# A change to a kernel

A Trainium2 kernel in raw Bass. Each change is traced through the code before it is run; then its result is given, and at the end why.

## The inputs

From the reference program:

~~~python
D_MODEL = 1024
BATCH = 1
SEQ = 256
DEPTH = 2
N_A = DEPTH // 2
N_B = DEPTH - N_A
POOL_WINDOWS = (2, 4, 8, 16)
POOL_GROUPS = len(POOL_WINDOWS)
GC = D_MODEL // POOL_GROUPS
N_HEADS = 16
HEAD_DIM = D_MODEL // N_HEADS
D_FF = 4 * D_MODEL
Q_BLOCK = 128
EPS = 1e-6
DEPTH_2 = 1
D_MIX = D_MODEL
D_CONV = D_MIX // 2
D_ATTN = D_MIX - D_CONV
CONV_WIDTH = 3
CONV_GROUPS = 8
HEAD_DIM_2 = 64
V_DIM = 2 * HEAD_DIM_2
N_HEADS_2 = D_ATTN // V_DIM
Q_WIDTH = N_HEADS_2 * 2 * HEAD_DIM_2
D_IN = 3 * D_CONV + 2 * Q_WIDTH + N_HEADS_2 * V_DIM
N_EXPERT_GROUPS = 4
EXPERTS_PER_GROUP = 8
TOP_K = 2
D_EXPERT = D_MODEL // 2
_drawn_inputs = setup_inputs
def setup_inputs(seed=0):
    out = dict(first_inputs(seed))
    for name, value in second_inputs(seed + 1).items():
        if name != "x":
            out[name + "_2"] = value
    return out
def setup_inputs(seed=0):
    import zlib
    import numpy as np
    out = dict(_drawn_inputs(seed))
    spreads = {}
    factors = {'attn_norm_g_2': 3.504,
     'conv_out_g_2': 12.953,
     'q_norm_g_2': 7.354,
     'k_norm_g_2': 8.0,
     'lambda_q1_2': 6.329,
     'lambda_k1_2': 5.414,
     'lambda_q2_2': 4.479,
     'lambda_k2_2': 8.0,
     'attn_subln_g_2': 8.0,
     'ffn_norm_g_2': 4.293}
    for name, (base, spread) in spreads.items():
        noise = np.random.default_rng([zlib.crc32(name.encode()), seed]).standard_normal(out[name].shape)
        drawn = base * np.exp(spread * noise) if base else spread * noise
        out[name] = __import__('jax').numpy.asarray(drawn.astype(out[name].dtype))
    for name, factor in factors.items():
        out[name] = (out[name] * factor).astype(out[name].dtype)
    return out
~~~

## The kernel

This version passes the check below. Parts that the changes do not touch are left out, as marked.

~~~python
from contextlib import ExitStack
import concourse.bass as bass
import numpy as np
from concourse import mybir
P = 128
D = 1024
T = 256
TT = T // P
KD = D // P
FF = 4096
COLS = 512
EPS = 1e-6
NEG = -1e30
HEADS, DH = 16, 64
# ... lines 15 to 20 left out
BATCH = P // SLOTS
GROUPS = NG * NE // BATCH
PASSES = T // SLOTS
RING = 4
# ... lines 25 to 32 left out
C_IDENT, C_NTRI, C_NONE, C_STRICT, C_CAUSAL, C_BEFORE, C_ONES, C_BLOCK, C_IOTA, C_RANK, C_END = (
# ... lines 34 to 36 left out
    row, col = i[:, None], i[None, :]
# ... lines 38 to 55 left out
S_GAINS, S_POOLG, S_QKG, S_CONVW, S_CONVG, S_SUBG, S_LAM, S_ROUTER, SMALL_END = (
# ... lines 57 to 72 left out
N_MLP = (1, 25)
N_KV = 17
N_WO = 23
N_IN = 41
N_WOUT = 47
N_MOE = 49
ROW_CHUNKS = {N_KV + 4, N_KV + 5, N_WO, N_WO + 1, N_IN + 2, N_WOUT, N_WOUT + 1}
PAIRS = RING // 2
# ... lines 81 to 86 stand in the diff
UNITS = TT * HEADS2
UNIT_STEP = {GATED + 3 * (u // 2) + u % 2: u for u in range(UNITS)}
# ... lines 89 to 108 left out
def build(nc, a, out):
    ctx = ExitStack()
    with ctx:
        def sem(name):
            return ctx.enter_context(nc.semaphore(name))
# ... lines 114 to 120 left out
        def sb(name, shape, dt=F32):
            return at(name, shape, region(4 * int(np.prod(shape[1:]))), dt)
        K = 1024
# ... lines 124 to 129 left out
        gains = packed[:, S_GAINS:S_POOLG].rearrange("p (g k) -> p g k", k=KD)
# ... lines 131 to 136 left out
        wr = packed[:, S_ROUTER:SMALL_END].rearrange("p (k e) -> p k e", k=KD)
        row = sb("row", [P, D])
# ... lines 139 to 150 stand in the diff
        small = sb("small", [P, 320])
        posm = sb("posm", [P, TT, NG * NE])
        comb = sb("comb", [P, TT, NG * NE])
# ... lines 154 to 158 left out
        w_hi = at("w_hi", [P, 4, 1024], w_base, F32R)
        w_lo = at("w_lo", [P, 4, 1024], w_base + 16 * K, F32R)
        mixT_hi = at("mixT_hi", [P, KD, T], w_base + 32 * K, F32R)
        mixT_lo = at("mixT_lo", [P, KD, T], w_base + 40 * K, F32R)
        hT_hi = at("hT_hi", [P, KD, T], w_base + 48 * K, F32R)
        hT_lo = at("hT_lo", [P, KD, T], w_base + 56 * K, F32R)
# ... lines 165 to 170 left out
        aT_hi = at("aT_hi", [P, 4, T], kqv + 8 * K, F32R)
        aT_lo = at("aT_lo", [P, 4, T], kqv + 12 * K, F32R)
        rT = at("rT", [P, 4, T], kqv + 16 * K)
        aT = at("aT", [P, 4, T], kqv + 20 * K)
        scratch = region(20 * K + 64)
        mg = at("mg", [P, TT, D], scratch)
# ... lines 177 to 186 left out
        ps = ctx.enter_context(nc.psum_tensor("ps", [P, 8, COLS], F32))
        acc = ps[:, 0:4, :].rearrange("p (t b) c -> p t (b c)", t=TT)
        def wk(b):
            return ps[:, 4 + b, :]
        ident = consts[:, C_IDENT:C_IDENT + P]
# ... lines 192 to 195 left out
        before = consts[:, C_BEFORE:C_BEFORE + P]
        ones = consts[:, C_ONES:C_ONES + P]
# ... lines 198 to 201 left out
        kT = kbuf[:, :].rearrange("p (k t) -> p k t", k=KD)
        qT = qbuf[:, :].rearrange("p (k t) -> p k t", k=KD)
# ... lines 204 to 214 left out
        o2 = h[:, :, 0:COLS]
        a2 = h[:, 0, COLS:D].rearrange("p (b t) -> p b t", b=2)
# ... lines 217 to 222 stand in the diff
        act_r = moe[:, 768:1280]
        act_s = moe[:, 1280:1792]
# ... lines 225 to 236 left out
        lo_ready = sem("lo_ready")
        quarters_used = sem("quarters_used")
        chunks_used = sem("chunks_used")
        row_loaded = sem("row_loaded")
        q_hi = sem("q_hi")
        q_lo = sem("q_lo")
# ... lines 243 to 252 left out
        dve_order = sem("dve_order")
        pe_order = sem("pe_order")
        x_ready = sem("x_ready")
# ... lines 256 to 261 stand in the diff
        hT_lo_ready = sem("hT_lo_ready")
        m_ready = sem("m_ready")
# ... lines 264 to 266 left out
        mg_ready = sem("mg_ready")
        r2_ready = sem("r2_ready")
        scaled = sem("scaled")
        relu_ready = sem("relu_ready")
        sq_hi = sem("sq_hi")
        sq_full = sem("sq_full")
        sq_ready = sem("sq_ready")
        proj_done = sem("proj_done")
        proj_taken = sem("proj_taken")
        v_taken = sem("v_taken")
# ... lines 277 to 283 left out
        oT_ready = sem("oT_ready")
# ... lines 285 to 347 left out
        def quarter(n, f):
            if n in ROW_CHUNKS:
                return slot(n)[:, 1024 * f:1024 * (f + 1)].rearrange("p (k w) -> p k w", k=KD)
            return slot(n).rearrange("p (k w) -> p k w", k=KD)[:, :, f * P:(f + 1) * P]
        def mlp_quarter(n, j, f):
            if j % 2:
                return slot(n)[:, 1024 * f:1024 * (f + 1)].rearrange("p (k w) -> p k w", k=KD)
            return slot(n).rearrange("p (k w) -> p k w", k=KD)[:, :, f * P:(f + 1) * P]
        def ahead_of(n, f):
            return n + (f + AHEAD) // 4, (f + AHEAD) % 4
# ... lines 358 to 477 left out
        def _(pe):
            mm = nc.tensor.matmul
            def mm3(out, lhs, rhs, start, stop, **kw):
                (a_hi, a_lo), (b_hi, b_lo) = lhs, rhs
                mm(out, a_hi, b_hi, start=start, stop=False, skip_group_check=True)
                mm(out, a_hi, b_lo, start=False, stop=False, skip_group_check=True)
                return mm(out, a_lo, b_hi, start=False, stop=stop, skip_group_check=True)
            def arrived(n):
                pe.wait_ge(slot_loaded[n % RING], 16 * (n // RING + 1))
            def split(n, f, i=0):
                pe.wait_ge(lo_ready, i * QI + (4 * (n - 1) + f + 1))
            def transposes(src, ready, count):
                for s in range(TT):
                    pe.wait_ge(ready, count - 1 + s)
                    for k in range(KD):
                        c = (k % 2) * T + s * P
# ... lines 494 to 504 stand in the diff
                for kk in range(2):
                    k = 2 * f + kk
                    for s in range(TT):
# ... lines 508 to 515 stand in the diff
                for k in (2 * b, 2 * b + 1):
                    for s in range(TT):
                        last = mm(wk(b)[:, (k % 2) * T + s * P:(k % 2) * T + T], h[:, s, k * P:(k + 1) * P],
# ... lines 519 to 524 left out
            for s in range(TT):
                for g in range(4):
                    for c in range(2):
                        last = mm(acc[:, s, 256 * g:256 * g + 256], yT[:, 2 * g + c, s * P:(s + 1) * P], pw[:, 2 * g + c, :],
                                  start=(c == 0), stop=(c == 1))
# ... lines 530 to 578 stand in the diff
                r, m = 64 * (i % 2), i // 2
                z = zbank(i)
                mm(z[:, 0:T], kT[r:r + 64, m, 0:P], qT[r:r + 64, m, :], start=True, stop=False, skip_group_check=True)
# ... lines 582 to 604 left out
            pe.wait_ge(v_taken, 4)
            for i in range(HEADS + 3):
# ... lines 607 to 610 left out
                if 2 <= i < HEADS + 2:
# ... lines 612 to 635 stand in the diff
                    mm(ps[:, 4, :], blockmean, sq2[:, 0:COLS], start=True, stop=True)
                    mm(ps[:, 5, :], blockmean, sq2[:, COLS:D], start=True, stop=True).then_inc(ms2_done, 1)
                elif i == 1:
                    pe.wait_ge(ms2_ready, 1)
                    mm(ps[:, 4, :], blockmean, sq2[:, 0:COLS], start=True, stop=True)
                    mm(ps[:, 5, :], blockmean, sq2[:, COLS:D], start=True, stop=True).then_inc(ms2_done, 1)
# ... lines 642 to 676 left out
            def turn_output(s):
                pe.wait_ge(o2n_ready, s + 1)
                pe.wait_ge(conv_gated, 4) if s == 0 else pe.wait_ge(ms2_ready, 6)
                for hd in range(4):
                    last = nc.tensor.transpose(ps[:, 4 + s, hd * P:(hd + 1) * P], o2[:, s, hd * VD:(hd + 1) * VD], ident)
                last.then_inc(o2T_done, 1)
# ... lines 683 to 698 stand in the diff
                    token_major([ps[:, 6 + s, :] for s in range(TT)], p - 8)
                elif p < OUT:
# ... lines 701 to 809 left out
        def _(act):
            order = Order(act, act_order)
            fn = nc.scalar.activation
            turns = [0]
            def sum_squares(src, s, scale=1.0):
                fn(h[:, s, :], src, ACT.Square, scale=scale, accum_out=ss[:, s:s + 1]).then_inc(ss_ready, 1)
            def rsqrt():
                act.wait_ge(ms_ready, turns[0] + 1)
                order(fn(lnv[:, :], ms[:, :], ACT.Ln))
                fn(r0[:, :], lnv[:, :], ACT.Exp, scale=-0.5).then_inc(r0_ready, 1)
                turns[0] += 1
            def pre_norm(x_count):
                for s in range(TT):
# ... lines 823 to 843 stand in the diff
                act.wait_ge(quarters_used, i * QI + (4 * n + f - 3))
                fn(w_hi[:, f, :].rearrange("p (k w) -> p k w", k=KD), src, ACT.Copy).then_inc(hi_ready, 1)
            def ahead(n, f):
                n, f = ahead_of(n, f)
                if n < N_MOE:
                    split(n, f, quarter(n, f))
            def ahead_step(p):
                p += AHEAD
                if p < STEPS:
                    n, f = step_quarter(p)
                    if f == 0:
                        act.wait_ge(slot_loaded[n % RING], 16 * (n // RING + 1))
                    act.wait_ge(quarters_used, 4 * N_IN + p - 3)
                    fn(w_hi[:, p % 4, :].rearrange("p (k w) -> p k w", k=KD), quarter(n, f), ACT.Copy).then_inc(hi_ready, 1)
# ... lines 858 to 867 left out
            for s in range(TT):
                act.wait_ge(scaled, s + 1)
                sum_squares(mg[:, s, :], s)
            rsqrt()
# ... lines 872 to 906 stand in the diff
            for i in range(HEADS + 4):
                if i < HEADS:
                    act.wait_ge(absz_ready, i + 1)
                    order(fn(att[:, 1, i % 3, :], att[:, 0, i % 3, :], ACT.Exp))
                    fn(att[:, 1, i % 3, :], att[:, 1, i % 3, :], ACT.Ln, bias=1.0).then_inc(log_ready, 1)
                if 2 <= i < HEADS + 2:
                    act.wait_ge(arg_done, i - 1)
                    fn(att[:, 3, (i - 2) % 3, :], ps[:, (i - 2) % 6, 0:384], ACT.Exp).then_inc(prob_ready, 1)
                if i >= 4 and i % 2 == 0:
                    m = (i - 4) // 2
# ... lines 917 to 928 stand in the diff
                return buf if i < 2 else buf[:, (i - 2) * T:(i - 1) * T]
            def wide_rsqrt(i):
                act.wait_ge(ms2_done, i + 1)
                src = ps[:, 4:6, :].rearrange("p b c -> p (b c)") if i < 2 else ps[:, 5, 0:T]
                fn(part(wms, i), src, ACT.Copy, bias=EPS).then_inc(ms2_ready, 1)
# ... lines 934 to 936 left out
            def squares(i):
                act.wait_ge(quarters_used, 4 * (N_IN + 1 + i))
                src = ps[:, 2 * i:2 * i + 2, :].rearrange("p b c -> p (b c)")
# ... lines 940 to 951 left out
            for p in range(STEPS):
                if p in UNIT_STEP:
# ... lines 954 to 956 left out
                    for c in range(2):
                        fn(e2[:, u % 2, c, 0:nk], ps[:, c, 0:nk], ACT.Exp, bias=st2[:, u % 2, c:c + 1],
                           accum_out=st2[:, u % 2, 2 + c:3 + c]).then_inc(e2_ready, 1)
                if p - 2 in UNIT_STEP:
# ... lines 961 to 963 left out
                    fn(a2T[:, u % 2, 0:nk], ps[:, 2, 0:nk], ACT.Copy).then_inc(a2T_ready, 1)
                if p == OUT + 1:
# ... lines 966 to 972 stand in the diff
                    act.wait_ge(quarters_used, 4 * N_IN + GATED)
                    for s in range(TT):
                        fn(v2[:, s, :], ps[:, 6 + s, :], ACT.Copy).then_inc(v2_ready, 1)
                if GATED < p <= OUT:
                    r, f = (p - 1 - GATED) % 3, (p - 1 - GATED) // 3
                    if r == 0:
                        act.wait_ge(quarters_used, 4 * N_IN + p)
# ... lines 980 to 1035 left out
        def _(dve):
# ... lines 1037 to 1040 left out
            def rsqrt():
                i = turns[0]
                dve.wait_ge(ss_ready, 2 * i + 2)
                ve.tensor_scalar(ms[:, :], ss[:, :], 1.0 / D, EPS, ALU.mult, ALU.add).then_inc(ms_ready, 1)
                dve.wait_ge(r0_ready, i + 1)
                order(ve.tensor_tensor(r1[:, :], r0[:, :], r0[:, :], ALU.mult))
                order(ve.scalar_tensor_tensor(r1[:, :], r1[:, :], -0.5, ms[:, :], ALU.mult, ALU.mult))
                order(ve.scalar_tensor_tensor(rstd[:, :], r1[:, :], 1.5, r0[:, :], ALU.add, ALU.mult))
                turns[0] += 1
            def normalise():
                rsqrt()
                for s in range(TT):
                    ve.tensor_scalar(h[:, s, :], x[:, s, :], rstd[:, s:s + 1], None, ALU.mult).then_inc(h_ready, 1)
            def add_to_x():
                rsqrt()
                for s in range(TT):
                    ve.scalar_tensor_tensor(x[:, s, :], mg[:, s, :], rstd[:, s:s + 1], x[:, s, :], ALU.mult, ALU.add)\
# ... lines 1058 to 1084 stand in the diff
                                 w_hi[:, f, :].rearrange("p (k w) -> p k w", k=KD).bitcast(F32), ALU.subtract).then_inc(lo_ready, 1)
            def ahead(n, f):
                n, f = ahead_of(n, f)
                if n < N_MOE:
                    split(n, f, quarter(n, f))
            def ahead_step(p):
                p += AHEAD
                if p < STEPS:
                    n, f = step_quarter(p)
                    dve.wait_ge(hi_ready, 4 * (N_IN - 1) + p + 1)
                    ve.tensor_tensor(w_lo[:, p % 4, :].rearrange("p (k w) -> p k w", k=KD), quarter(n, f),
                                     w_hi[:, p % 4, :].rearrange("p (k w) -> p k w", k=KD).bitcast(F32), ALU.subtract)\
                      .then_inc(lo_ready, 1)
# ... lines 1098 to 1109 left out
            for s in range(TT):
                dve.wait_ge(quarters_used, 2 * s + 2)
                ve.tensor_tensor(mg[:, s, :], acc[:, s, :], scale_row[:, :], ALU.mult).then_inc(scaled, 1)
            for s in range(TT):
                dve.wait_ge(ss_ready, 2 * turns[0] + s + 1)
# ... lines 1115 to 1151 stand in the diff
                    order(ve.tensor_scalar(att[:, 2, i % 3, :], ps[:, i % 6, 0:384], 0.0, None, ALU.max))
                    ve.scalar_tensor_tensor(att[:, 0, i % 3, :], att[:, 2, i % 3, :], -2.0, ps[:, i % 6, 0:384],
                                            ALU.mult, ALU.add).then_inc(absz_ready, 1)
                if 1 <= i <= HEADS:
                    dve.wait_ge(log_ready, i)
                    ve.tensor_tensor(att[:, 2, (i - 1) % 3, :], att[:, 2, (i - 1) % 3, :], att[:, 1, (i - 1) % 3, :],
                                     ALU.add).then_inc(lp_ready, 1)
                if i >= 4 and i % 2 == 0:
                    m = (i - 4) // 2
                    dve.wait_ge(oT_hi, m + 1)
# ... lines 1162 to 1173 stand in the diff
            order(ve.tensor_scalar(qg8[:, :], qkg[:, 0:1], DH ** -0.5, None, ALU.mult))
            order(ve.tensor_scalar(subg[:, :], subg[:, :], 1.0 - LAM_INIT, None, ALU.mult))
# ... lines 1176 to 1228 left out
            for p in range(STEPS):
                if p in UNIT_STEP:
                    u = UNIT_STEP[p]
                    dve.wait_ge(s2_done, u + 1)
                    ve.tensor_reduce(st2[:, u % 2, 0:2], ps[:, 0:2, 0:(u // 4 + 1) * P], AX.X, ALU.max,
# ... lines 1234 to 1240 stand in the diff
                    conv_input((p - GATED) // 3, p)
                if p in UNIT_STEP:
# ... lines 1243 to 1404 left out
~~~

## The check

Each version is built for the chip and then run in the instruction-level simulator with its race detector on. The run must end, and the outputs must be finite and agree with the reference within bounds. A version can fail by a data race, a semaphore race, a deadlock, NaN or inf, wrong values, a read of memory that it has not written, or a refusal by the build. The simulator fills memory that was never written with NaN and refuses most reads of bytes that still belong to an earlier tile.

## Change 1, to the kernel above

~~~diff
--- before.py
+++ after.py
@@ -81,6 +81,7 @@
 PAIR_ITERS = FF // COLS // PAIRS
 QI = 4 * RING
 AHEAD = 2
+HALVES = (8, 9, 17)
 GATED = 12
 OUT = 24
 STEPS = 32
@@ -139,12 +140,15 @@
         qg8 = sb("qg8", [P, 1])
         lam = sb("lam", [P, 8])
         ss = sb("ss", [P, 2])
+        ss4 = sb("ss4", [P, 4])
         ms = sb("ms", [P, 2])
         lnv = sb("lnv", [P, 2])
         r0 = sb("r0", [P, 2])
         r1 = sb("r1", [P, 2])
         rstd = sb("rstd", [P, 2])
         rstd2 = sb("rstd2", [P, 2])
+        rstd2s = sb("rstd2s", [P, 2])
+        rows = sb("rows", [P, T])
         st2 = sb("st2", [P, 2, 8])
         inv_sum = sb("inv_sum", [P, UNITS])
         sub = sb("sub", [P, 6, 8])
@@ -217,6 +221,7 @@
         a2T = h[:, 1, COLS:D].rearrange("p (b t) -> p b t", b=2)
         xrT = kbuf[:, :].rearrange("p (k t) -> p k t", k=KD)
         lgT = qbuf[0:NG + NG * NE, 0:T]
+        diag = small[:, 0:T].rearrange("p (s t) -> p s t", s=TT)
         G = moe[:, 0:256].rearrange("p (s c) -> p s c", s=TT)
         Gw = moe[:, 256:512].rearrange("p (s c) -> p s c", s=TT)
         S = moe[:, 512:768]
@@ -256,6 +261,16 @@
         ss_ready = sem("ss_ready")
         ms_ready = sem("ms_ready")
         r0_ready = sem("r0_ready")
+        half_done = sem("half_done")
+        post_squares = sem("post_squares")
+        post_ms = sem("post_ms")
+        post_r0 = sem("post_r0")
+        pre_squares = sem("pre_squares")
+        pre_ms = sem("pre_ms")
+        pre_r0 = sem("pre_r0")
+        diag_ready = sem("diag_ready")
+        rows_done = sem("rows_done")
+        rows_ready = sem("rows_ready")
         h_ready = sem("h_ready")
         hT_banks = sem("hT_banks")
         hT_hi_ready = sem("hT_hi_ready")
@@ -494,11 +509,25 @@
                         last = nc.tensor.transpose(wk(k // 2)[:, c:c + P], src[:, s, k:D:KD], ident)
                         if s == 1 and k % 2:
                             last.then_inc(hT_banks, 1)
-            def channel_major(out, b, ops, ready=None):
+            def turn_half(src, s, ready, count, bank):
+                pe.wait_ge(ready, count)
+                for k in range(KD):
+                    last = nc.tensor.transpose(ps[:, bank + k // 4, (k % 4) * P:(k % 4 + 1) * P], src[:, s, k:D:KD], ident)
+                    if k % 4 == 3:
+                        last.then_inc(hT_banks, 1)
+            def channel_half(out, b, s, turn, fresh=True):
+                w = [q[:, b, :].rearrange("p (k w) -> p k w", k=KD) for q in (w_hi, w_lo)]
+                t = slice(s * P, (s + 1) * P)
+                for k in range(KD):
+                    if k % 4 == 0:
+                        pe.wait_ge(hT_lo_ready, 4 * turn + 2 * s + k // 4 + 1)
+                    last = mm3(out[:, t], [q[:, k, :] for q in w], [q[:, k, t] for q in (hT_hi, hT_lo)],
+                               s == 0 and k == 0 and fresh, s == 1 and k == KD - 1)
+                if s == 1:
+                    last.then_inc(quarters_used, 1)
+            def channel_major(out, b, ops):
                 w = [q[:, b, :].rearrange("p (k w) -> p k w", k=KD) for q in (w_hi, w_lo)]
                 for k in range(KD):
-                    if ready is not None:
-                        ready(k)
                     last = mm3(out, [q[:, k, :] for q in w], [q[:, k, :] for q in ops], k == 0, k == KD - 1)
                 last.then_inc(quarters_used, 1)
             def token_major(outs, f):
@@ -508,8 +537,6 @@
                         last = mm3(outs[s], [q[:, k, s * P:(s + 1) * P] for q in (hT_hi, hT_lo)],
                                    [q[:, f, kk * COLS:(kk + 1) * COLS] for q in (w_hi, w_lo)], k == 0, k == KD - 1)
                 last.then_inc(quarters_used, 1)
-            def hT_tile(turn):
-                return lambda k: pe.wait_ge(hT_lo_ready, 4 * turn + k // 2 + 1) if k % 2 == 0 else None
             pe.wait_ge(poolm_loaded, 16)
             pe.wait_ge(h_ready, 2)
             for b in range(4):
@@ -530,49 +557,81 @@
                     if g % 2:
                         last.then_inc(quarters_used, 1)
             def mlp(layer, turn, x_count):
+                n0 = N_MLP[layer]
+                def up(j, i):
+                    for f in range(4):
+                        split(n0 + 2 * j, f, i)
+                        channel_major(wk(f)[:, 0:T], f, (hT_hi, hT_lo))
+                def down(j, i):
+                    for s in range(TT):
+                        for f in range(4):
+                            if s == 0:
+                                split(n0 + 2 * j + 1, f, i)
+                                pe.wait_ge(sq_ready, i * (4 * PAIRS) + (32 * layer + 4 * j + f + 1))
+                            for half in range(2):
+                                last = mm3(acc[:, s, half * COLS:(half + 1) * COLS],
+                                           [q[:, f, s * P:(s + 1) * P] for q in (aT_hi, aT_lo)],
+                                           [q[:, f, half * COLS:(half + 1) * COLS] for q in (w_hi, w_lo)], False, False)
+                            if s == 1:
+                                last.then_inc(quarters_used, 1)
+                            elif f == 3:
+                                last.then_inc(half_done, 1)
+                turn_half(x, 0, x_ready, x_count - 1, 0)
+                if layer == 0:
+                    turn_half(x, 1, x_ready, x_count, 2)
+                for s in range(TT):
+                    for f in range(4):
+                        if s == 0:
+                            split(n0, f)
+                        channel_half(wk(f), f, s, turn)
+                        if s == 0 and f == 2 and layer:
+                            turn_half(x, 1, x_ready, x_count, 2)
                 for s in range(TT):
                     for half in range(2):
                         mm(acc[:, s, half * COLS:(half + 1) * COLS], zero_t[:, 0:P], zero_t[:, 0:COLS],
                            start=True, stop=True)
-                transposes(x, x_ready, x_count)
-                pe.wait_ge(hT_lo_ready, 4 * turn + 4)
-                n0 = N_MLP[layer]
-                with pe.Fori(0, PAIR_ITERS) as i:
-                    for j in range(PAIRS):
-                        n = n0 + 2 * j
-                        for f in range(4):
-                            split(n, f, i)
-                            channel_major(wk(f)[:, 0:T], f, (hT_hi, hT_lo))
-                        for f in range(4):
-                            split(n + 1, f, i)
-                            pe.wait_ge(sq_ready, i * (4 * PAIRS) + (32 * layer + 4 * j + f + 1))
-                            for s in range(TT):
-                                for half in range(2):
-                                    last = mm3(acc[:, s, half * COLS:(half + 1) * COLS],
-                                               [q[:, f, s * P:(s + 1) * P] for q in (aT_hi, aT_lo)],
-                                               [q[:, f, half * COLS:(half + 1) * COLS] for q in (w_hi, w_lo)], False, False)
-                            last.then_inc(quarters_used, 1)
+                with pe.Fori(0, PAIR_ITERS - 1) as i:
+                    down(0, i)
+                    up(1, i)
+                    down(1, i)
+                    up(0, i + 1)
+                down(0, PAIR_ITERS - 1)
+                up(1, PAIR_ITERS - 1)
+                down(1, PAIR_ITERS - 1)
             pe.wait_ge(scaled, 2)
             pe.wait_ge(zero_ready, 1)
             pe.wait_ge(consts_loaded, 16)
             mlp(0, 0, 2)
-            transposes(h, h_ready, 4)
-            for t in range(16):
+            turn_half(x, 0, x_ready, 3, 0)
+            for s in range(TT):
+                for f in range(4):
+                    if s == 0:
+                        split(N_KV, f)
+                    channel_half(wk(f), f, s, 1)
+                    if s == 0 and f == 2:
+                        turn_half(x, 1, x_ready, 4, 2)
+                    if s == 1 and f == 2:
+                        pe.wait_ge(diag_ready, 2)
+                        for c in range(TT):
+                            last = mm(wk(2)[:, T + c * P:T + (c + 1) * P], ones, diag[:, c, :], start=False, stop=True,
+                                      skip_group_check=True)
+                        last.then_inc(rows_done, 1)
+            for t in range(4, 16):
                 n, f = N_KV + t // 4, t % 4
-                if 4 <= t < 8 or t >= 12:
+                if t < 8 or t >= 12:
                     pe.wait_ge(proj_taken, t - 3)
                 split(n, f)
                 if t < 8:
-                    channel_major(ps[:, f, 0:T], f, (hT_hi, hT_lo), ready=hT_tile(1) if t == 0 else None)
+                    channel_major(wk(f)[:, 0:T], f, (hT_hi, hT_lo))
                 else:
                     if t == 8:
                         pe.wait_ge(q_lo, 4)
-                    channel_major(wk(f)[:, 0:T], f, (mixT_hi, mixT_lo))
+                    channel_major(ps[:, f, 0:T], f, (mixT_hi, mixT_lo))
             pe.wait_ge(proj_taken, 8)
             for i in range(2):
                 for f in range(4):
                     split(N_KV + 4 + i, f)
-                    token_major([acc[:, s, i * COLS:(i + 1) * COLS] for s in range(TT)], f)
+                    token_major([wk(2 * s + i) for s in range(TT)], f)
             def zbank(i):
                 return ps[:, i % 6, :]
             def scores(i):
@@ -612,24 +671,30 @@
                     args(i - 2)
                 if i >= 3:
                     weighted(i - 3)
-            def project(m):
-                for s in range(TT):
+            def project(m, tokens=range(TT)):
+                for s in tokens:
                     for half in range(2):
                         last = mm3(acc[:, s, half * COLS:(half + 1) * COLS],
                                    [q[:, m, s * P:(s + 1) * P] for q in (mixT_hi, mixT_lo)],
                                    [q[:, m % 4, half * COLS:(half + 1) * COLS] for q in (w_hi, w_lo)],
                                    m == 0, m == KD - 1)
-                last.then_inc(quarters_used, 1)
+                if 1 in tokens:
+                    last.then_inc(quarters_used, 1)
+                elif m == KD - 1:
+                    last.then_inc(half_done, 1)
             pe.wait_ge(prob_ready, HEADS)
-            for m in range(KD):
-                split(N_WO + m // 4, m % 4)
+            for m in range(4):
+                split(N_WO, m)
                 if m % 2 == 0:
                     pe.wait_ge(oT_ready, m + 2)
                 project(m)
-            pe.wait_ge(mg_ready, 4)
-            pe.wait_ge(ss_ready, 12)
+            pe.wait_ge(oT_ready, KD)
+            for s in range(TT):
+                for m in range(4, KD):
+                    if s == 0:
+                        split(N_WO + 1, m % 4)
+                    project(m, [s])
             mlp(1, 2, 6)
-            transposes(h, h_ready, 6)
             def mean_squares(i):
                 pe.wait_ge(sq2_ready, i + 1)
                 if i == 0:
@@ -683,16 +748,24 @@
             def bank_free(p):
                 r, f = (p - 2 - GATED) % 3, (p - 2 - GATED) // 3
                 return (xc_ready, cu_ready, conv_gated)[r], f + 1
-            for p in range(STEPS):
+            turn_half(h, 0, h_ready, 3, 4)
+            for s in range(TT):
+                for f in range(4):
+                    if s == 0:
+                        pe.wait_ge(lo_ready, 4 * (N_IN - 1) + f + 1)
+                    channel_half(ps[:, f // 2, f % 2 * T:f % 2 * T + T], f, s, 3, f % 2 == 0)
+                if s == 0:
+                    turn_half(h, 1, h_ready, 4, 6)
+            for p in range(4, STEPS):
                 if p in UNIT_STEP:
                     scores2(UNIT_STEP[p])
                 if p == OUT:
                     out2(UNITS - 1)
                     pe.wait_ge(cu_ready, 4)
-                pe.wait_ge(lo_ready, 4 * (N_IN - 1) + p + 1)
+                if p >= 4:
+                    pe.wait_ge(lo_ready, 4 * (N_IN - 1) + p + 1)
                 if p < 4:
-                    channel_major(ps[:, p // 2, (p % 2) * T:(p % 2) * T + T], p % 4, (hT_hi, hT_lo),
-                                  ready=hT_tile(3) if p == 0 else None)
+                    pass
                 elif p < 8:
                     channel_major(ps[:, p // 2, (p % 2) * T:(p % 2) * T + T], p % 4, (hT_hi, hT_lo))
                 elif p < GATED:
@@ -823,21 +896,35 @@
                     act.wait_ge(x_ready, x_count - 1 + s) if x_count else act.wait_ge(x_loaded, 16)
                     sum_squares(x[:, s, :], s)
                 rsqrt()
-            def post_norm(chunks, turn, pre_scale=None):
-                act.wait_ge(quarters_used, 4 * chunks)
-                for s in range(TT):
-                    if s == 1:
-                        act.wait_ge(mg_ready, 2 * turn - 1)
-                    sum_squares(acc[:, s, :], s, 1.0 if pre_scale is None else pre_scale[:, s:s + 1])
-                rsqrt()
-            def take_hT(turn, gain, dst, ready, again=False):
-                for b in range(4):
-                    act.wait_ge(hT_banks, 4 * turn + b + 1)
-                    if again:
-                        act.wait_ge(hT_lo_ready, 4 * turn + b + 1)
-                    for k in (2 * b, 2 * b + 1):
-                        last = fn(dst[:, k, :], wk(b)[:, (k % 2) * T:(k % 2) * T + T], ACT.Copy, scale=gains[:, gain, k:k + 1])
-                    last.then_inc(ready, 1)
+            def post_half(edge, chunks, s, scale):
+                if s == 0:
+                    act.wait_ge(half_done, HALVES[edge])
+                else:
+                    act.wait_ge(mg_ready, 4 * edge + 4)
+                for half in range(2):
+                    if s == 0 and half == 1:
+                        act.wait_ge(mg_ready, 4 * edge + 1)
+                    fn(h[:, s, half * COLS:(half + 1) * COLS], acc[:, s, half * COLS:(half + 1) * COLS], ACT.Square,
+                       scale=scale[:, s:s + 1] if scale is not None else 1.0 / 32,
+                       accum_out=ss4[:, 2 * s + half:2 * s + half + 1]).then_inc(post_squares, 1)
+            def post_rsqrt(edge, s):
+                act.wait_ge(post_ms, 2 * edge + s + 1)
+                order(fn(lnv[:, s:s + 1], ms[:, s:s + 1], ACT.Ln))
+                fn(r0[:, s:s + 1], lnv[:, s:s + 1], ACT.Exp, scale=-0.5).then_inc(post_r0, 1)
+            def pre_half(edge, s):
+                act.wait_ge(x_ready, 2 * edge + 3 + s)
+                fn(h[:, s, :], x[:, s, :], ACT.Square, scale=1.0 / 32, accum_out=ss[:, s:s + 1]).then_inc(pre_squares, 1)
+            def pre_rsqrt(edge, s):
+                act.wait_ge(pre_ms, 2 * edge + s + 1)
+                order(fn(lnv[:, s:s + 1], ms[:, s:s + 1], ACT.Ln))
+                fn(r0[:, s:s + 1], lnv[:, s:s + 1], ACT.Exp, scale=-0.5).then_inc(pre_r0, 1)
+            def take_half(turn, s, bank, gain):
+                for b in range(2):
+                    act.wait_ge(hT_banks, 4 * turn + 2 * s + b + 1)
+                    for k in range(4 * b, 4 * b + 4):
+                        last = fn(hT_hi[:, k, s * P:(s + 1) * P], ps[:, bank + b, (k % 4) * P:(k % 4 + 1) * P], ACT.Copy,
+                                  scale=gains[:, gain, k:k + 1])
+                    last.then_inc(hT_hi_ready, 1)
             def split(n, f, src, i=0):
                 if f == 0:
                     act.wait_ge(slot_loaded[n % RING], i * 16 + 16 * (n // RING + 1))
@@ -872,35 +959,70 @@
             act.wait_ge(consts_loaded, 16)
             fn(identr[:, :], ident, ACT.Copy).then_inc(maskr_ready, 1)
             fn(strictr[:, :], strict, ACT.Copy).then_inc(maskr_ready, 1)
-            def mlp(layer, turn, x_count):
-                take_hT(turn, 0 if layer == 0 else 3, hT_hi, hT_hi_ready)
-                pre_norm(x_count)
+            def edge_to_mlp(edge, chunks, n, turn, gain, scale):
+                post_half(edge, chunks, 0, scale)
+                post_rsqrt(edge, 0)
+                for f in range(3):
+                    split(n, f, quarter(n, f))
+                take_half(turn, 0, 0, gain)
+                post_half(edge, chunks, 1, scale)
+                split(n, 3, quarter(n, 3))
+                post_rsqrt(edge, 1)
+                pre_half(edge, 0)
+                take_half(turn, 1, 2, gain)
+                pre_half(edge, 1)
+                pre_rsqrt(edge, 0)
+                pre_rsqrt(edge, 1)
+            def mlp(layer):
                 n0 = N_MLP[layer]
-                with act.Fori(0, PAIR_ITERS) as i:
-                    for j in range(2 * PAIRS):
+                def square(j, f, i):
+                    n = n0 + j
+                    act.wait_ge(quarters_used, i * QI + (4 * n + f + 1))
+                    fn(rT[:, f, :], wk(f)[:, 0:T], ACT.Relu).then_inc(relu_ready, 1)
+                    act.wait_ge(relu_ready, i * (4 * PAIRS) + (32 * layer + 4 * (j // 2) + f + 1))
+                    fn(aT_hi[:, f, :], rT[:, f, :], ACT.Square).then_inc(sq_hi, 1)
+                def step(j, f, i):
+                    n2, f2 = ahead_of(n0 + j, f)
+                    split(n2, f2, mlp_quarter(n2, n2 - n0, f2), i)
+                    if j % 2 == 0:
+                        square(j, f, i)
+                square(0, 0, 0)
+                square(0, 1, 0)
+                step(0, 2, 0)
+                step(0, 3, 0)
+                with act.Fori(0, PAIR_ITERS - 1) as i:
+                    for j in (1, 2, 3):
                         for f in range(4):
-                            n = n0 + j
-                            n2, f2 = ahead_of(n, f)
-                            split(n2, f2, mlp_quarter(n2, n2 - n0, f2), i)
-                            if j % 2 == 0:
-                                act.wait_ge(quarters_used, i * QI + (4 * n + f + 1))
-                                fn(rT[:, f, :], wk(f)[:, 0:T], ACT.Relu).then_inc(relu_ready, 1)
-                                act.wait_ge(relu_ready, i * (4 * PAIRS) + (32 * layer + 4 * (j // 2) + f + 1))
-                                fn(aT_hi[:, f, :], rT[:, f, :], ACT.Square).then_inc(sq_hi, 1)
-                act.wait_ge(r2_ready, layer + 1)
-                post_norm(n0 + 16, 1 + 2 * layer, rstd2)
-            mlp(0, 0, 2)
-            pre_norm(4)
-            take_hT(1, 1, hT_hi, hT_hi_ready)
-            take_hT(1, 2, mixT_hi, q_hi, again=True)
-            for t in range(16):
+                            step(j, f, i)
+                    for f in range(4):
+                        if f < 2:
+                            n2, f2 = ahead_of(n0, f)
+                            split(n2, f2, mlp_quarter(n2, 0, f2), i + 1)
+                            square(0, f, i + 1)
+                        else:
+                            step(0, f, i + 1)
+                for j in (1, 2, 3):
+                    for f in range(4 if j < 3 else 2):
+                        step(j, f, PAIR_ITERS - 1)
+            take_half(0, 0, 0, 0)
+            for f in (2, 3):
+                split(1, f, quarter(1, f))
+            take_half(0, 1, 2, 0)
+            pre_norm(2)
+            mlp(0)
+            act.wait_ge(r2_ready, 1)
+            edge_to_mlp(0, N_MLP[0] + 16, N_KV, 1, 1, rstd2s)
+            for k in range(KD):
+                last = fn(mixT_hi[:, k, :].rearrange("p (s t) -> p s t", s=TT),
+                          ps[:, k // 4:4:2, (k % 4) * P:(k % 4 + 1) * P], ACT.Copy, scale=gains[:, 2, k:k + 1])
+                if k % 2:
+                    last.then_inc(q_hi, 1)
+            for t in range(2, 16):
                 n, f = N_KV + t // 4, t % 4
                 ahead(n, f)
-                act.wait_ge(quarters_used, 4 * n + f + 1)
-                if t < 8:
-                    fn(kT[:, t, :], ps[:, f, 0:T], ACT.Copy).then_inc(proj_taken, 1)
-                else:
-                    fn(qT[:, t - 8, :], wk(f)[:, 0:T], ACT.Copy, scale=DH ** -0.5).then_inc(proj_taken, 1)
+                if t == 3:
+                    act.wait_ge(rows_done, 1)
+                    fn(rows[:, :], wk(2)[:, T:2 * T], ACT.Copy).then_inc(rows_ready, 1)
             for n in (N_KV + 4, N_KV + 5):
                 for f in range(4):
                     ahead(n, f)
@@ -917,12 +1039,24 @@
                     act.wait_ge(o_done, m + 1)
                     fn(mixT_hi[:, m, :], wk(2 + m % 2)[:, 0:T], ACT.Copy).then_inc(oT_hi, 1)
             for n in (N_WO, N_WO + 1):
-                for f in range(4):
+                for f in range(4 if n == N_WO else 2):
                     ahead(n, f)
-            post_norm(N_WO + 2, 2)
-            mlp(1, 2, 6)
-            pre_norm(8)
-            take_hT(3, 4, hT_hi, hT_hi_ready)
+            edge_to_mlp(1, N_WO + 2, N_MLP[1], 2, 3, None)
+            mlp(1)
+            post_half(2, N_IN, 0, rstd2s)
+            post_rsqrt(2, 0)
+            split(N_IN, 0, quarter(N_IN, 0))
+            pre_half(2, 0)
+            pre_rsqrt(2, 0)
+            split(N_IN, 1, quarter(N_IN, 1))
+            post_half(2, N_IN, 1, rstd2s)
+            take_half(3, 0, 4, 4)
+            post_rsqrt(2, 1)
+            for f in (2, 3):
+                split(N_IN, f, quarter(N_IN, f))
+            pre_half(2, 1)
+            pre_rsqrt(2, 1)
+            take_half(3, 1, 6, 4)
             act.wait_ge(lam_dots, 1)
             fn(lam[:, 2:4], lam[:, 0:2], ACT.Exp).then_inc(lam_exp, 1)
             def part(buf, i):
@@ -966,7 +1100,8 @@
                     output_rsqrt(1)
                 if p == 4 or p == 8:
                     squares(p // 8)
-                ahead_step(p)
+                if p >= 2:
+                    ahead_step(p)
                 if p == 6 or p == 10:
                     wide_rsqrt(p // 8)
                 if p == GATED:
@@ -1058,27 +1193,52 @@
                       .then_inc(x_ready, 1)
                 xs[0] += 2
                 dve.wait_ge(x_ready, xs[0])
-            def post_norm(chunks, turn, pre_scale=None):
-                dve.wait_ge(row_loaded, 16 * turn)
-                dve.wait_ge(quarters_used, 4 * chunks)
-                for s in (1, 0):
-                    if s == 0:
-                        dve.wait_ge(ss_ready, 2 * turns[0] + 1)
-                    if pre_scale is None:
-                        last = ve.tensor_tensor(mg[:, s, :], acc[:, s, :], row[:, :], ALU.mult)
+            def post_half(edge, chunks, s, scaled2):
+                dve.wait_ge(row_loaded, 16 * (edge + 1))
+                if s == 0:
+                    dve.wait_ge(half_done, HALVES[edge])
+                else:
+                    dve.wait_ge(quarters_used, 4 * chunks)
+                for half in (1, 0):
+                    if s == 0 and half == 0:
+                        dve.wait_ge(post_squares, 4 * edge + 1)
+                    c = slice(half * COLS, (half + 1) * COLS)
+                    if scaled2:
+                        last = ve.scalar_tensor_tensor(mg[:, s, c], acc[:, s, c], rstd2[:, s:s + 1], row[:, c], ALU.mult, ALU.mult)
                     else:
-                        last = ve.scalar_tensor_tensor(mg[:, s, :], acc[:, s, :], pre_scale[:, s:s + 1], row[:, :], ALU.mult, ALU.mult)
+                        last = ve.tensor_tensor(mg[:, s, c], acc[:, s, c], row[:, c], ALU.mult)
                     last.then_inc(mg_ready, 1)
-                dve.wait_ge(mg_ready, 2 * turn)
-                add_to_x()
+            def newton(s):
+                order(ve.tensor_tensor(r1[:, s:s + 1], r0[:, s:s + 1], r0[:, s:s + 1], ALU.mult))
+                order(ve.scalar_tensor_tensor(r1[:, s:s + 1], r1[:, s:s + 1], -0.5, ms[:, s:s + 1], ALU.mult, ALU.mult))
+                order(ve.scalar_tensor_tensor(rstd[:, s:s + 1], r1[:, s:s + 1], 1.5, r0[:, s:s + 1], ALU.add, ALU.mult))
+            def post_mean(edge, s):
+                dve.wait_ge(post_squares, 4 * edge + 2 * s + 2)
+                ve.scalar_tensor_tensor(ms[:, s:s + 1], ss4[:, 2 * s:2 * s + 1], EPS, ss4[:, 2 * s + 1:2 * s + 2], ALU.add, ALU.add)\
+                  .then_inc(post_ms, 1)
+            def post_add(edge, s):
+                dve.wait_ge(post_r0, 2 * edge + s + 1)
+                newton(s)
+                dve.wait_ge(mg_ready, 4 * edge + 2 * s + 2)
+                ve.scalar_tensor_tensor(x[:, s, :], mg[:, s, :], rstd[:, s:s + 1], x[:, s, :], ALU.mult, ALU.add)\
+                  .then_inc(x_ready, 1)
+            def pre_mean(edge, s):
+                dve.wait_ge(pre_squares, 2 * edge + s + 1)
+                ve.tensor_scalar(ms[:, s:s + 1], ss[:, s:s + 1], EPS, None, ALU.add).then_inc(pre_ms, 1)
+            def pre_half(edge, s):
+                pre_mean(edge, s)
+                dve.wait_ge(pre_r0, 2 * edge + s + 1)
+                newton(s)
+            def take_half(turn, s, bank, gain):
+                for b in range(2):
+                    dve.wait_ge(hT_hi_ready, 4 * turn + 2 * s + b + 1)
+                    for k in range(4 * b, 4 * b + 4):
+                        t = slice(s * P, (s + 1) * P)
+                        last = lower(hT_lo[:, k, t], ps[:, bank + b, (k % 4) * P:(k % 4 + 1) * P], gains[:, gain, k:k + 1],
+                                     hT_hi[:, k, t])
+                    last.then_inc(hT_lo_ready, 1)
             def lower(dst, src, gain, upper):
                 return ve.scalar_tensor_tensor(dst, src, gain, upper.bitcast(F32), ALU.mult, ALU.subtract)
-            def take_hT(base, gain, upper, dst, hi, ready):
-                for b in range(4):
-                    dve.wait_ge(hi, base + b + 1)
-                    for k in (2 * b, 2 * b + 1):
-                        last = lower(dst[:, k, :], wk(b)[:, (k % 2) * T:(k % 2) * T + T], gains[:, gain, k:k + 1], upper[:, k, :])
-                    last.then_inc(ready, 1)
             def split(n, f, src, i=0):
                 dve.wait_ge(hi_ready, i * QI + (4 * (n - 1) + f + 1))
                 ve.tensor_tensor(w_lo[:, f, :].rearrange("p (k w) -> p k w", k=KD), src,
@@ -1115,37 +1275,97 @@
                 order(ve.tensor_tensor(mg[:, s, :], mg[:, s, :], row[:, :], ALU.mult))
             add_to_x()
             dve.wait_ge(consts_loaded, 16)
-            def mlp(layer, turn):
-                take_hT(4 * turn, 0 if layer == 0 else 3, hT_hi, hT_lo, hT_hi_ready, hT_lo_ready)
-                rsqrt()
-                ve.tensor_tensor(rstd2[:, :], rstd[:, :], rstd[:, :], ALU.mult).then_inc(r2_ready, 1)
+            def square_rstd():
+                dve.wait_ge(dve_order, order.base + order.n)
+                order(ve.tensor_tensor(rstd2[:, :], rstd[:, :], rstd[:, :], ALU.mult))
+                ve.tensor_scalar(rstd2s[:, :], rstd2[:, :], 1.0 / 32, None, ALU.mult).then_inc(r2_ready, 1)
+            def edge_to_mlp(edge, chunks, n, turn, gain, scaled2):
+                post_half(edge, chunks, 0, scaled2)
+                post_mean(edge, 0)
+                post_add(edge, 0)
+                split(n, 0, quarter(n, 0))
+                post_half(edge, chunks, 1, scaled2)
+                take_half(turn, 0, 0, gain)
+                for f in (1, 2):
+                    split(n, f, quarter(n, f))
+                post_mean(edge, 1)
+                post_add(edge, 1)
+                split(n, 3, quarter(n, 3))
+                take_half(turn, 1, 2, gain)
+                pre_half(edge, 0)
+                pre_half(edge, 1)
+            def mlp(layer):
                 n0 = N_MLP[layer]
-                with dve.Fori(0, PAIR_ITERS) as i:
-                    for j in range(2 * PAIRS):
+                def square(j, f, i):
+                    done = 32 * layer + 4 * (j // 2) + f
+                    dve.wait_ge(relu_ready, i * (4 * PAIRS) + (done + 1))
+                    ve.tensor_tensor(aT[:, f, :], rT[:, f, :], rT[:, f, :], ALU.mult).then_inc(sq_full, 1)
+                    dve.wait_ge(sq_full, i * (4 * PAIRS) + (done + 1))
+                    dve.wait_ge(sq_hi, i * (4 * PAIRS) + (done + 1))
+                    ve.tensor_tensor(aT_lo[:, f, :], aT[:, f, :], aT_hi[:, f, :].bitcast(F32), ALU.subtract)\
+                      .then_inc(sq_ready, 1)
+                def step(j, f, i):
+                    n2, f2 = ahead_of(n0 + j, f)
+                    split(n2, f2, mlp_quarter(n2, n2 - n0, f2), i)
+                    if j % 2 == 0:
+                        square(j, f, i)
+                square(0, 0, 0)
+                square(0, 1, 0)
+                step(0, 2, 0)
+                step(0, 3, 0)
+                with dve.Fori(0, PAIR_ITERS - 1) as i:
+                    for j in (1, 2, 3):
                         for f in range(4):
-                            n2, f2 = ahead_of(n0 + j, f)
-                            split(n2, f2, mlp_quarter(n2, n2 - n0, f2), i)
-                            if j % 2 == 0:
-                                done = 32 * layer + 4 * (j // 2) + f
-                                dve.wait_ge(relu_ready, i * (4 * PAIRS) + (done + 1))
-                                ve.tensor_tensor(aT[:, f, :], rT[:, f, :], rT[:, f, :], ALU.mult).then_inc(sq_full, 1)
-                                dve.wait_ge(sq_full, i * (4 * PAIRS) + (done + 1))
-                                dve.wait_ge(sq_hi, i * (4 * PAIRS) + (done + 1))
-                                ve.tensor_tensor(aT_lo[:, f, :], aT[:, f, :], aT_hi[:, f, :].bitcast(F32), ALU.subtract)\
-                                  .then_inc(sq_ready, 1)
+                            step(j, f, i)
+                    for f in range(4):
+                        if f < 2:
+                            n2, f2 = ahead_of(n0, f)
+                            split(n2, f2, mlp_quarter(n2, 0, f2), i + 1)
+                            square(0, f, i + 1)
+                        else:
+                            step(0, f, i + 1)
+                for j in (1, 2, 3):
+                    for f in range(4 if j < 3 else 2):
+                        step(j, f, PAIR_ITERS - 1)
                 dve.wait_ge(r2_ready, layer + 1)
-                post_norm(n0 + 16, 1 + 2 * layer, rstd2)
-            mlp(0, 0)
-            normalise()
-            take_hT(4, 1, hT_hi, hT_lo, hT_hi_ready, hT_lo_ready)
-            take_hT(0, 2, mixT_hi, mixT_lo, q_hi, q_lo)
-            for n in range(N_KV, N_KV + 6):
+            take_half(0, 0, 0, 0)
+            for f in (2, 3):
+                split(1, f, quarter(1, f))
+            take_half(0, 1, 2, 0)
+            rsqrt()
+            square_rstd()
+            mlp(0)
+            edge_to_mlp(0, N_MLP[0] + 16, N_KV, 1, 1, True)
+            for s in range(TT):
+                ve.tensor_scalar(diag[:, s, :], ident, rstd[:, s:s + 1], None, ALU.mult).then_inc(diag_ready, 1)
+            for k in range(KD):
+                if k % 2 == 0:
+                    dve.wait_ge(q_hi, k // 2 + 1)
+                last = lower(mixT_lo[:, k, :].rearrange("p (s t) -> p s t", s=TT),
+                             ps[:, k // 4:4:2, (k % 4) * P:(k % 4 + 1) * P], gains[:, 2, k:k + 1],
+                             mixT_hi[:, k, :].rearrange("p (s t) -> p s t", s=TT))
+                if k % 2:
+                    last.then_inc(q_lo, 1)
+            for t in range(16):
+                n, f = N_KV + t // 4, t % 4
+                if t >= 2:
+                    ahead(n, f)
+                if t == 0:
+                    dve.wait_ge(rows_ready, 1)
+                dve.wait_ge(quarters_used, 4 * n + f + 1)
+                if t < 8:
+                    ve.tensor_tensor(kT[:, t, :], wk(f)[:, 0:T], rows[:, :], ALU.mult).then_inc(proj_taken, 1)
+                else:
+                    ve.scalar_tensor_tensor(qT[:, t - 8, :], ps[:, f, 0:T], DH ** -0.5, rows[:, :], ALU.mult, ALU.mult)\
+                      .then_inc(proj_taken, 1)
+            for n in (N_KV + 4, N_KV + 5):
                 for f in range(4):
                     ahead(n, f)
             for i in range(2):
                 dve.wait_ge(quarters_used, 4 * (N_KV + 5 + i))
                 for s in range(TT):
-                    ve.tensor_copy(v[:, s, i * COLS:(i + 1) * COLS], acc[:, s, i * COLS:(i + 1) * COLS]).then_inc(v_taken, 1)
+                    ve.tensor_scalar(v[:, s, i * COLS:(i + 1) * COLS], wk(2 * s + i), rstd[:, s:s + 1], None, ALU.mult)\
+                      .then_inc(v_taken, 1)
             for i in range(HEADS + 4):
                 if i < HEADS:
                     dve.wait_ge(z_done, i + 1)
@@ -1162,12 +1382,28 @@
                     ve.tensor_tensor(mixT_lo[:, m, :], wk(2 + m % 2)[:, 0:T], mixT_hi[:, m, :].bitcast(F32), ALU.subtract)\
                       .then_inc(oT_ready, 1)
             for n in (N_WO, N_WO + 1):
-                for f in range(4):
+                for f in range(4 if n == N_WO else 2):
                     ahead(n, f)
-            post_norm(N_WO + 2, 2)
-            mlp(1, 2)
-            normalise()
-            take_hT(12, 4, hT_hi, hT_lo, hT_hi_ready, hT_lo_ready)
+            edge_to_mlp(1, N_WO + 2, N_MLP[1], 2, 3, False)
+            square_rstd()
+            mlp(1)
+            post_half(2, N_IN, 0, True)
+            post_mean(2, 0)
+            post_add(2, 0)
+            split(N_IN, 0, quarter(N_IN, 0))
+            pre_half(2, 0)
+            ve.tensor_scalar(h[:, 0, :], x[:, 0, :], rstd[:, 0:1], None, ALU.mult).then_inc(h_ready, 1)
+            post_half(2, N_IN, 1, True)
+            split(N_IN, 1, quarter(N_IN, 1))
+            take_half(3, 0, 4, 4)
+            post_mean(2, 1)
+            post_add(2, 1)
+            split(N_IN, 2, quarter(N_IN, 2))
+            pre_half(2, 1)
+            ve.tensor_scalar(h[:, 1, :], x[:, 1, :], rstd[:, 1:2], None, ALU.mult).then_inc(h_ready, 1)
+            split(N_IN, 3, quarter(N_IN, 3))
+            take_half(3, 1, 6, 4)
+            xs[0] = 8
             for c in range(2):
                 order(ve.tensor_tensor(lamv[:, 2 * c, :], lamv[:, 2 * c, :], lamv[:, 2 * c + 1, :], ALU.mult))
                 order(ve.tensor_reduce(lam[:, c:c + 1], lamv[:, 2 * c, :], AX.X, ALU.add))
@@ -1234,7 +1470,8 @@
                                      negate=True).then_inc(nm_ready, 1)
                 if GATED < p <= OUT and (p - GATED) % 3 == 0:
                     conv_gate((p - GATED) // 3 - 1, p)
-                ahead_step(p)
+                if p >= 2:
+                    ahead_step(p)
                 if p == 6 or p == 10:
                     normed(p // 8)
                 if GATED < p <= OUT and (p - GATED) % 3 == 2:
~~~

### Trace

1. Hunks in order.
- Constant `HALVES = (8, 9, 17)`; new SBUF `ss4`, `rstd2s`, `rows`; `diag` is a view of `small[:, 0:256]`; ten new semaphores.
- PE: `turn_half`, `channel_half`, `ready` dropped, `hT_tile` removed.
- PE `mlp`: transposes into banks 0-3, first up chunk by halves, zeroing moved after it, loop rotated, `half_done`.
- PE K/V/Q: K to `wk(f)`, Q to `ps[:, f]`, V to `wk(2s+i)`, `rows` matmul into `wk(2)[:, T:2T]`.
- PE `project` by token; waits on `mg_ready` 4 and `ss_ready` 12 removed.
- PE layer-2 entry: transposes of `h` into banks 4-7, step loop starts at 4.
- ACT: `post_half`, `pre_half`, `take_half`, `edge_to_mlp`, rotated `mlp`, the `kT`/`qT` copies removed, `rows` copy; `ahead_step` only for p >= 2.
- DVE: the matching halves, `square_rstd`, `diag`, `kT`/`qT`/`v` scaled from PSUM, `ahead_step` for p >= 2.

2. Counts. FF//COLS = 8, PAIRS = 2, PAIR_ITERS = 4. `down` runs 2×3 + 2 = 8 times per `mlp`, one `half_done` each (s == 0, f == 3). After mlp 0: 8. `project(7, [0])` adds one: 9. After mlp 1: 17. This matches `HALVES`. `hT_banks`, `hT_hi_ready`, `hT_lo_ready` take 2 per half, 4 per turn, and the waits `4*turn + 2*s + b + 1` fit. `mg_ready`: `post_half` gives 2 per s, 4 per edge. `x_ready`: 2 after the pool `add_to_x`, then 3, 4 at edge 0, 5, 6 at edge 1; `turn_half(x, 0, x_ready, 3, 0)` and `x_count - 1 = 5` agree.

3. Splits. ACT `mlp`: `step(0,2,0)` looks ahead to (n0+1, 0), so quarters 0-3 of n0 come from earlier: (1,2),(1,3) explicit for layer 0, and `edge_to_mlp` for N_KV and 25. The tail `range(4 if j < 3 else 2)` ends at chunk n0+15 quarter 3, so chunk n0+16 is split by the edge. t = 2 looks ahead to (18, 0). `ahead_step(2)` gives p = 4. The `hi_ready`/`lo_ready` sequence has no gap on the printed lines.

4. `down` with s outer: `quarters_used` for quarter f fires only in the s == 1 pass. ACT's split of (n+1, 0) waits `4*(n+1) - 3`, which is quarter (n, 0) of the down chunk, given at s == 1, f == 0. PE's s == 0 pass needs only quarters of chunk n, whose splits wait on the up chunk. No cycle forms there.

5. Edge 0, ACT against DVE on `acc` (s = 0 is banks 0, 1; s = 1 banks 2, 3). DVE reads bank 1 first while ACT reads bank 0. ACT's half 1 waits `mg_ready` 1, DVE's half 0 waits `post_squares` 1. For s = 1, ACT waits `mg_ready` 4, both DVE halves. The two readers are kept apart. PE's `turn_half(x, 0, …, 0)` overwrites banks 0, 1 after `x_ready` 3, which follows `post_mean` (`post_squares` 2) and `mg_ready` 2. Banks 2, 3 follow `x_ready` 4, behind `post_squares` 4 and `mg_ready` 4. Closed.

6. ACT split of (17, 0) waits `quarters_used` 65, (17,1) 66, (17,2) 67, all from the s == 1 pass of the last `down`, which needs nothing further. DVE's `post_half(0, 17, 1)` waits 68, then `take_half`; PE's `channel_half` waits `hT_lo_ready` 5 after `lo_ready` for (17,0), which DVE issues earlier. The order is consistent.

7. PE zeroing of `acc` in `mlp`. It follows `channel_half(…, s=1)`, which waited `hT_lo_ready` 4·turn+4; DVE's last `lower` reads bank 3 after `hT_hi_ready`. Both readers of banks 0-3 are done.

8. The new second read of the transposed banks: after `edge_to_mlp(0, …)`, ACT runs
`fn(mixT_hi[:, k, :]…, ps[:, k // 4:4:2, (k % 4) * P:(k % 4 + 1) * P], …)`.
For k = 0..3 this reads banks 0 and 2; for k = 4..7 banks 1 and 3. The old code guarded this with `if again: act.wait_ge(hT_lo_ready, 4 * turn + b + 1)`; that wait is gone. Does another wait replace it? ACT's preceding lines: `take_half(1, 1, 2)`, `pre_half(0, 1)`, `pre_rsqrt(0, 0)` waiting `pre_ms` 1, `pre_rsqrt(0, 1)` waiting `pre_ms` 2. DVE: `take_half(1, 1, 2)`, then `pre_mean` incrementing `pre_ms`. So `pre_ms` comes from a later DVE instruction in a strict FIFO queue, behind a wait on `pre_squares`, and the DVE reads of banks 2, 3 precede it. The Trainium skill (PSUM — Partial Sum Buffer) states the VectorE queue is strict FIFO; these are reads, so the later completion covers them. Closed against `take_half`.

9. The same loop against DVE's `mixT_lo` loop. ACT increments `q_hi` after k = 1, 3, 5, 7. DVE waits `q_hi` 1, then reads for k = 0, 1 `ps[:, 0:4:2, 0:256]`, banks 0 and 2. ACT meanwhile goes on to k = 2, 3, which read `ps[:, 0:4:2, 256:512]`, the same banks 0 and 2, all 128 partitions. Nothing orders DVE's k = 0, 1 against ACT's k = 2, 3: ACT has no wait inside the loop, DVE waits only for count 1. The same holds for DVE k = 4, 5 (`q_hi` 3) against ACT k = 6, 7 on banks 1 and 3. DVE's earlier waits are `pre_r0` 2, before ACT's loop begins. In the old code each `q_hi` count covered one whole bank `wk(b)`. The Trainium skill (PSUM — Partial Sum Buffer) states that a ScalarE read and a VectorE read of one bank and quadrant collide, even on disjoint columns. This is an unordered same-bank pair.

10. `rows` on bank 6. PE writes `wk(2)[:, T:2T]` with `start=False` after `channel_half(wk(2), 2, 1)`. The s = 0 matmul with start cleared the bits of the whole bank, so columns 256-511 are overwritten. ACT reads after `rows_done`; DVE reads `wk(2)[:, 0:T]` at t = 2 after `rows_ready`. PE rewrites `wk(2)` at t = 6 after `proj_taken` 3. At t = 0 DVE reads bank 4 once `rows_ready` has come, which is after f = 0 finished. Closed. ACT waits `rows_done` at t = 3, PE needs `diag_ready` 2, DVE gives it before `q_hi`; no cycle.

11. Q into `ps[:, f]` waits `q_lo` 4 at t = 8, after the last reads of banks 0-3. t = 12 waits `proj_taken` 9. V into banks 4-7 waits `proj_taken` 8. The first attention `scores` writes banks 0.. after `v_taken` 4, which DVE issues after the `qT` reads.

12. Layer-2 entry. `turn_half(h, 0, h_ready, 3, 4)`: the pool gave 2, DVE gives 3 and 4. DVE's write of `h[:, 0]` follows `pre_squares` for ACT's scratch write. `channel_half` s = 0, f = 2 writes bank 1 and f = 0 bank 0, both free. With `fresh = f % 2 == 0`, f = 1 finds cleared bits and overwrites; s = 1 columns are still clear. ACT's `post_half(2,·,1)` writes `h[:, 1]` only. No fault there.

13. Scaling. `scale=1/32` squared gives 1/1024 = 1/D; `rstd2s` carries it for the scaled edges. `rows[p, t] = rstd[t]` by ones × diag. `small` is reused later by left-out router lines.

14. Weighing. Counts balance, no deadlock shows, and values look consistent. The one open fault is step 9: ScalarE and VectorE reading banks 0, 2 and then 1, 3 with no order between them, on every schedule unordered. The forecast is a PSUM bank conflict reported as a data race; a pass would require that read-against-read pairs go unreported.

Verdict before the run: it fails with a data race (chance of passing: 33 in 100).

### Result

The version failed with a data race.

~~~text
PsumBankConflict: PSUM bank conflict (core 0): DVE READ(ps) and the earlier Activation READ(ps) both use PSUM bank 0, partitions 0-31, and nothing orders them: the earlier instruction is Activation instruction #200 and engine DVE is only synchronized with Activation instructions through #198.
Prior Instruction I-5537 : ACT Activation out=[dt.float32r@mixT_hi_80_set+768:[[2048, 128], [1, 256]]] in=[dt.float32@ps_set+384:[[4096, 128], [1024, 2], [1, 128]], 0, dt.float32@packed_54_set+19:[[746, 128], [1, 1]], 0] func=ActivationFunctionType.Copy  update:S[q_hi]++1
Current Instruction I-6703 : DVE TensorScalarPtr wait:S[q_hi]>=1 out=[dt.float32r@mixT_lo_81_set:[[2048, 128], [1, 256]]] in=[dt.float32@ps_set:[[4096, 128], [1024, 2], [1, 128]], dt.float32@packed_54_set+16:[[746, 128], [1, 1]], dt.float32@mixT_hi_80_set:[[2048, 128], [1, 256]]] op0=AluOpType.mult reverse0=False op1=AluOpType.subtract reverse1=False apply_transpose=False is_tensor_scalar_addr=False is_scalar_tensor_tensor=True is_tensor_tensor_scan=False negate_second_output=False 
~~~

## Trying a fix

Step 9 found it: Activation #200 is ACT's k = 3 copy, reading `ps_set+384`; DVE's k = 0 read, behind `S[q_hi]>=1`, knows only #198, k = 1. Both use bank 0. The wait must count every ACT copy of its bank pair: two for k = 0..3, four for k = 4..7.

~~~diff
--- before.py
+++ after.py
@@ -1340,6 +1340,6 @@
                 ve.tensor_scalar(diag[:, s, :], ident, rstd[:, s:s + 1], None, ALU.mult).then_inc(diag_ready, 1)
             for k in range(KD):
-                if k % 2 == 0:
-                    dve.wait_ge(q_hi, k // 2 + 1)
+                if k % 4 == 0:
+                    dve.wait_ge(q_hi, k // 2 + 2)
                 last = lower(mixT_lo[:, k, :].rearrange("p (s t) -> p s t", s=TT),
                              ps[:, k // 4:4:2, (k % 4) * P:(k % 4 + 1) * P], gains[:, 2, k:k + 1],
~~~

With counts 2 and 4, DVE enters banks 0 and 2 after ACT's k = 3, and banks 1 and 3 after k = 7; meanwhile ACT reads only the other pair. ACT's loop waits on nothing from DVE's, so no cycle arises, and `q_lo` still reaches 4. The remaining risk is a later fault that this stop hid, chiefly against left-out lines such as the reload of `row`, which likely waits on counts not printed. A pass is the likelier result. Chance of passing: 70 in 100.

The patched version passed the check.

The run confirms the order of 2 and 4; the patched version was not run on a chip. It cures the fault, giving up only DVE's early start on a bank that ACT still reads; one wait for `q_hi` 4 before the loop would also do, with more order. "ACT reads only the other pair" is too narrow: ACT may also read `wk(2)[:, T:2 * T]`, bank 6. The fear about `row` guessed at left-out lines.

## Why change 1 failed

The rule that decides comes from the Trainium skill (PSUM — Partial Sum Buffer): two engines that access one bank and quadrant at the same time collide, read against read and on disjoint columns alike. Before the change each `q_hi` count covered the whole bank `wk(b)`, so one count was enough. On a chip (not run), an overlap raises `PSUM_COLLISION` and can give the readers wrong data, as that page states.

The trace in hindsight. Step 9 decided it and holds. The result settles the doubt of step 14: the checker does report read-against-read pairs. Step 9's second pair, DVE k = 4, 5 against ACT k = 6, 7 on banks 1 and 3, is also gone in the patched version, whose second wait follows k = 7. Step 3's split sequence, step 11's `v_taken` guard on `scores`, step 12's `h_ready` count from the pool and step 13's reuse of `small` rested partly on left-out lines. Step 4's "needs only quarters of chunk n" leaves out `sq_ready`, for which the s == 0 pass also waits; that count follows from the up chunk, so its conclusion stands.

To carry over. When a change re-lays a PSUM result so that several loop trips share a bank, recheck each hand-off semaphore between ScalarE and VectorE: the count waited for must cover all of the first engine's reads of that bank and quadrant that nothing else orders against the second engine's reads, since two readers at the same time collide even on disjoint columns.
